# A change to a kernel

A Trainium2 kernel in Tile. Each change is traced through the code before it is run; then its result is given, and at the end why.

## The inputs

From the reference program:

~~~python
D_MODEL = 1024
BATCH = 1
SEQ = 512
DEPTH = 1
N_META = 16
POOL_WIDTH = D_MODEL
POOL_GROUPS = 4
POOL_GROUP_DIM = POOL_WIDTH // POOL_GROUPS
POOL_WINDOWS = (2, 4, 8, 16)
SSM_EXPAND = 2
D_INNER = SSM_EXPAND * D_MODEL
SSM_HEAD_DIM = 64
SSM_HEADS = D_INNER // SSM_HEAD_DIM
SSM_GROUPS = 8
HEADS_PER_GROUP = SSM_HEADS // SSM_GROUPS
D_STATE = 128
CONV_WIDTH = 4
CHUNK = 128
D_XBC = D_INNER + 2 * SSM_GROUPS * D_STATE
D_FF = 4 * D_MODEL
N_BRANCHES = 2
EPS = 1e-5
OFF_POOL = 0
OFF_Z = OFF_POOL + POOL_WIDTH
OFF_XBC = OFF_Z + D_INNER
OFF_DT = OFF_XBC + D_XBC
OFF_GATE = OFF_DT + SSM_HEADS
IN_COLS = OFF_GATE + N_BRANCHES * D_MODEL
kernel_name = "hybrid_pool_ssd_gated_parallel"
_drawn_inputs = setup_inputs
def setup_inputs(seed: int = 0) -> dict:
    key = jax.random.key(seed)
    ks = jax.random.split(key, 24)
    f32 = jnp.float32
    nrm = lambda k, shape, s: jax.random.normal(k, shape, f32) * s
    dt_init = jnp.exp(jax.random.uniform(ks[9], (DEPTH, SSM_HEADS), f32, np.log(1e-3), np.log(1e-1)))
    return {
        "x": nrm(ks[0], (BATCH, SEQ, D_MODEL), 1.0),
        "meta_tokens": nrm(ks[1], (N_META, D_MODEL), 1.0),
        "mix_norm_w": 1.0 + nrm(ks[2], (DEPTH, D_MODEL), 0.02),
        "w_in": nrm(ks[3], (DEPTH, D_MODEL, IN_COLS), D_MODEL ** -0.5),
        "b_gate": nrm(ks[4], (DEPTH, N_BRANCHES * D_MODEL), 0.02),
        "pool_w_group": nrm(ks[5], (DEPTH, POOL_GROUPS, POOL_GROUP_DIM, POOL_GROUP_DIM), POOL_GROUP_DIM ** -0.5),
        "pool_scale": 1.0 + nrm(ks[6], (DEPTH, POOL_WIDTH), 0.02),
        "w_pool_up": nrm(ks[7], (DEPTH, POOL_WIDTH, D_MODEL), POOL_WIDTH ** -0.5),
        "conv_w": nrm(ks[8], (DEPTH, CONV_WIDTH, D_XBC), CONV_WIDTH ** -0.5),
        "conv_b": nrm(ks[10], (DEPTH, D_XBC), 0.02),
        "dt_bias": dt_init + jnp.log(-jnp.expm1(-dt_init)),
        "a_log": jnp.log(jax.random.uniform(ks[11], (DEPTH, SSM_HEADS), f32, 1.0, 16.0)),
        "d_skip": 1.0 + nrm(ks[12], (DEPTH, SSM_HEADS), 0.02),
        "ssd_norm_w": 1.0 + nrm(ks[13], (DEPTH, D_INNER), 0.02),
        "w_ssd_out": nrm(ks[14], (DEPTH, D_INNER, D_MODEL), D_INNER ** -0.5),
        "w_o": nrm(ks[15], (DEPTH, D_MODEL, D_MODEL), D_MODEL ** -0.5),
        "mlp_norm_w": 1.0 + nrm(ks[16], (DEPTH, D_MODEL), 0.02),
        "w_ff1": nrm(ks[17], (DEPTH, D_MODEL, D_FF), D_MODEL ** -0.5),
        "w_ff2": nrm(ks[18], (DEPTH, D_FF, D_MODEL), 0.5 * D_FF ** -0.5),
        "final_norm_w": 1.0 + nrm(ks[19], (D_MODEL,), 0.02),
    }
def setup_inputs(seed=0):
    import zlib
    import numpy as np
    out = dict(_drawn_inputs(seed))
    spreads = {}
    factors = {'mix_norm_w': 3.344,
     'b_gate': 8.0,
     'pool_scale': 6.852,
     'conv_b': 24.968,
     'd_skip': 64.0,
     'ssd_norm_w': 48.392,
     'mlp_norm_w': 16.776,
     'final_norm_w': 8.091}
    for name, (base, spread) in spreads.items():
        noise = np.random.default_rng([zlib.crc32(name.encode()), seed]).standard_normal(out[name].shape)
        drawn = base * np.exp(spread * noise) if base else spread * noise
        out[name] = __import__('jax').numpy.asarray(drawn.astype(out[name].dtype))
    for name, factor in factors.items():
        out[name] = (out[name] * factor).astype(out[name].dtype)
    return out
~~~

## The kernel

This version passes the check below. Parts that the changes do not touch are left out, as marked.

~~~python
from contextlib import ExitStack, nullcontext
import numpy as np
import concourse.bass as bass
from concourse import mybir
from concourse._compat import with_exitstack
from concourse.masks import make_identity
F32 = mybir.dt.float32
F32R = mybir.dt.float32r
AF = mybir.ActivationFunctionType
ALU = mybir.AluOpType
P = 128
D = 1024
SEQ = 512
NM = 16
L = SEQ + NM
HALF = L // 2
NK = D // P
G = 8
R = 4
HEADS = 32
DI = 2048
FF = 4096
EPS = 1e-5
WIN = (2, 4, 8, 16)
OFF_Z = 1024
OFF_XBC = 3072
OFF_DT = 7168
OFF_GATE = 7200
V_MIX, V_BG, V_PS, V_CW, V_CB, V_DS, V_SN, V_MN, V_DTB, V_AL = (
    0, 8, 24, 32, 160, 192, 208, 224, 232, 233)
V_N = 234
GATES_FIRST = 4
GATE_AT = {1: 4, 2: 5, 3: 6}
POOL_ORDER = (3, 2, 1, 0)
MERGE = (0, 4, 1, 5, 2, 6, 3, 7)
WO_ORDER = [(q, i) for q in ("b11", "b12", "b22") for i in range(2)]
WARM = 9
SKIP = 8
TN = (L - SKIP) // 2
SUMS_AT = (1, 2, 3, 5)
@with_exitstack
def kernel_body(ctx: ExitStack, tc, xT, x, w, vec, fnw, out):
    nc = tc.nc
    act, dve, pe, pool = nc.scalar, nc.vector, nc.tensor, nc.gpsimd
    const = ctx.enter_context(tc.tile_pool(name="const", bufs=1, side="left"))
    wp = ctx.enter_context(tc.tile_pool(name="wp", bufs=4, side="left"))
    dram = ctx.enter_context(tc.tile_pool(name="dram", bufs=1, space=bass.MemoryType.DRAM))
    psa = ctx.enter_context(tc.tile_pool(name="psa", bufs=2, space=bass.MemoryType.PSUM))
    psb = ctx.enter_context(tc.tile_pool(name="psb", bufs=4, space=bass.MemoryType.PSUM))
    nblk = [0]
    def block_tiles():
        b = nblk[0]
        nblk[0] += 1
        return (b, wp.tile([P, 1024], F32, tag="raw", name=f"raw{b}", bufs=3),
                wp.tile([P, 1024], F32R, tag="whi", name=f"whi{b}"),
                wp.tile([P, 1024], F32R, tag="wlo", name=f"wlo{b}"))
    def block_load(t, c):
        nc.sync.dma_start(t[1][:, c], w[t[0], :, c])
    def block_part(t, c):
        block_load(t, c)
        block_split(t, c)
    def block_split(t, c):
        b, raw, hi, lo = t
        act.copy(hi[:, c], raw[:, c])
        dve.tensor_tensor(lo[:, c], raw[:, c], hi[:, c].bitcast(F32), op=ALU.subtract)
    def block():
        t = block_tiles()
        block_part(t, slice(0, 1024))
        return t[2:]
    def raw_block():
        b = nblk[0]
        nblk[0] += 1
        t = wp.tile([P, 1024], F32, tag="raw", name=f"raw{b}", bufs=3)
        nc.sync.dma_start(t, w[b])
        return t
    def split_form(src, c, name):
        hi = wp.tile([P, 1024], F32R, tag="whi", name=f"whi{name}")
        lo = wp.tile([P, 1024], F32R, tag="wlo", name=f"wlo{name}")
        act.copy(hi[:, c], src[:, c])
        dve.tensor_tensor(lo[:, c], src[:, c], hi[:, c].bitcast(F32), op=ALU.subtract)
        return hi, lo
    def units():
        while True:
            hi, lo = block()
            for j in range(NK):
                yield hi[:, j * P : (j + 1) * P], lo[:, j * P : (j + 1) * P]
    def mm3s(ps, pairs, first=True, last=True):
        for n, ((ah, al), (bh, bl)) in enumerate(pairs):
            pe.matmul(ps, ah, bh, start=first and n == 0, stop=False)
            pe.matmul(ps, ah, bl, start=False, stop=False)
        for n, ((ah, al), (bh, bl)) in enumerate(pairs):
            pe.matmul(ps, al, bh, start=False, stop=last and n == len(pairs) - 1)
    ident = const.tile([P, P], F32, name="ident")
    make_identity(nc, ident)
    ones_r = const.tile([P, P], F32R, name="ones_r")
    ones_f = const.tile([P, P], F32, name="ones_f")
    dve.memset(ones_f, 1.0)
    dve.tensor_copy(ones_r, ones_f)
    tri = const.tile([P, P], F32, name="tri")
    pool.affine_select(out=tri, in_=ones_f, compare_op=ALU.is_ge, fill=0.0, base=0,
                       pattern=[[1, P]], channel_multiplier=-1)
    sel = const.tile([P, 2, P], F32, name="sel")
    dve.tensor_copy(sel[:, 0, :], ident[:, P - 1 : P].to_broadcast([P, P]))
    dve.tensor_copy(sel[:, 1, :], ident[:, NM - 1 : NM].to_broadcast([P, P]))
    eps = const.tile([P, 1], F32, name="eps")
    dve.memset(eps, EPS)
    vs = const.tile([P, V_N], F32, name="vs")
    nc.scalar.dma_start(vs, vec)
    def col(off, i, n=P):
        return vs[:n, off + i : off + i + 1]
    dtok = const.tile([P, 2, 4, HEADS], F32, name="dtok")
    dtm = const.tile([NM, 2, HEADS], F32, name="dtm")
    dec = const.tile([P, 4, HEADS], F32, name="dec")
    cdec = const.tile([P, 4, HEADS], F32, name="cdec")
    decm = const.tile([NM, HEADS], F32, name="decm")
    u_stack = ExitStack()
    up = u_stack.enter_context(tc.tile_pool(name="up", bufs=1, side="left"))
    uh = [up.tile([P, 64 + SEQ], F32R, name=f"uh{k}")[:, 64 - NM :] for k in range(NK)]
    ul = [up.tile([P, 64 + SEQ], F32R, name=f"ul{k}")[:, 64 - NM :] for k in range(NK)]
    gc_stack = ExitStack()
    gc = gc_stack.enter_context(tc.tile_pool(name="gc", bufs=2, side="left", reuse_waits="tile"))
    m1p = ctx.enter_context(tc.tile_pool(name="m1p", bufs=1, side="right", reuse_waits="tile"))
    m1 = [m1p.tile([P, SEQ], F32, tag=f"m1_{d}", name=f"m1_{d}") for d in range(NK)]
    def psum2(name):
        return psa.tile([P, 1024], F32, tag="mm", name=name)
    def psum1(name):
        return psb.tile([P, 512], F32, tag="s", name=name)
    def proj_step(outs, k, wblk, rhs):
        wh, wl = (t[:, k * P : (k + 1) * P] for t in wblk)
        for o, c in outs:
            pe.matmul(o, wh, rhs[0][k][:, c], start=k == 0, stop=False)
            pe.matmul(o, wh, rhs[1][k][:, c], start=False, stop=False)
        for o, c in outs:
            pe.matmul(o, wl, rhs[0][k][:, c], start=False, stop=k == NK - 1)
    def proj(outs, wblk, rhs):
        for part in range(2):
            for k in range(NK):
                wt = wblk[part][:, k * P : (k + 1) * P]
                for o, c in outs:
                    pe.matmul(o, wt, rhs[0][k][:, c], start=part == 0 and k == 0, stop=part == 1 and k == NK - 1)
                    if part == 0:
                        pe.matmul(o, wt, rhs[1][k][:, c], start=False, stop=False)
    def wide(ps, skip=0):
        h = (L - skip) // 2
        runs = [(ps[:, 512 - h : 512], slice(skip, skip + h)),
                (ps[:, 512 : 512 + h], slice(skip + h, L))]
        return runs, ps[:, 512 - h : 512 + h]
    def narrow(ps):
        return [(ps, slice(NM, L))]
    pre_stack = ExitStack()
    pre = pre_stack.enter_context(tc.tile_pool(name="pre", bufs=1, side="right"))
    xt = [pre.tile([P, L], F32, name=f"xt{k}") for k in range(NK)]
    xh = [pre.tile([P, 64 + SEQ], F32R, name=f"xh{k}")[:, 64 - NM :] for k in range(NK)]
    xl = [pre.tile([P, 64 + SEQ], F32R, name=f"xl{k}")[:, 64 - NM :] for k in range(NK)]
    pre.tile([P, 24], F32, name="x_pad")
    rsb = pre.tile([P, L], F32, name="rsb")
    q = pre.tile([P, L], F32, name="q")
    X, U = (xh, xl), (uh, ul)
    H = HEADS
    HF = (slice(0, HALF), slice(HALF, L))
# ... lines 161 to 165 left out
    wdt = pre.tile([P, NK, H], F32, name="wdt")
    wB, wC = block_tiles(), block_tiles()
    e32 = pre.tile([P, 2 * H], F32, name="e32")[:, :H]
# ... lines 169 to 174 left out
    def x_load(k):
        nc.sync.dma_start(xt[k], xT[:, k, :])
    def x_split(k):
        act.activation(xh[k], xt[k], AF.Copy, scale=col(V_MIX, k))
        dve.scalar_tensor_tensor(xl[k], xt[k], col(V_MIX, k), xh[k].bitcast(F32),
                                 op0=ALU.mult, op1=ALU.subtract)
    def dt_step(kb):
        for i, run in enumerate(HF):
            for c in range(4):
                k = kb + c
                pe.matmul(pdt[i][c * H : (c + 1) * H, :HALF], wdt[:, k, :], xt[k][:, run],
                          start=kb == 0, stop=kb == 4, skip_group_check=True)
    def bc_step(k):
        proj_step(runsB, k, wB[2:], X)
        proj_step(runsC, k, wC[2:], X)
# ... lines 190 to 200 left out
    def square(k):
        if k == 0:
            act.activation(q, xt[k], AF.Square)
        else:
            s = pre.tile([P, L], F32, tag="sq", name=f"sq{k}", bufs=2)
            act.activation(s, xt[k], AF.Square)
            dve.tensor_tensor(q, q, s, op=ALU.add)
# ... lines 208 to 221 left out
    dts_ = pre.tile([P, L], F32, name="dtp")
# ... lines 223 to 225 left out
    for o, n, at in ((0, P, lambda c: NM + c * P), (P, NM, lambda c: 0)):
# ... lines 227 to 230 left out
    def col_sums(name, qt, n2, tags, bufs=1):
        qh = n2.tile(list(qt.shape), F32R, tag=tags[0], name=f"qh{name}", bufs=bufs)
        ql = n2.tile(list(qt.shape), F32R, tag=tags[1], name=f"ql{name}", bufs=bufs)
        act.copy(qh, qt)
        dve.tensor_tensor(ql, qt, qh.bitcast(F32), op=ALU.subtract)
        return qh, ql
    NT = L // 6
# ... lines 238 to 240 left out
    rs = pre.tile([NT, 6], F32, name="rs")
    rsh = pre.tile([NT, 6], F32R, name="rsh")
    rsl = pre.tile([NT, 6], F32R, name="rsl")
# ... lines 244 to 248 left out
    for t, name in ((rsh, "dgh"), (rsl, "dgl")):
        d = pre.tile([NT, 6, NT], F32R, tag="sq", name=name, bufs=2)
# ... lines 251 to 261 left out
    dp = dts.enter_context(tc.tile_pool(name="dp", bufs=1, side="right"))
    W = P + NM
    def dtile(name):
        return dp.tile([P, W], F32, name=name)
# ... lines 266 to 272 left out
    ea = dp.tile([P, 1], F32, name="ea")
# ... lines 274 to 288 left out
    acs_d = dram.tile([H, SEQ], F32, name="acs_d")
# ... lines 290 to 307 left out
    u_d = [dram.tile([P, 2 * TN], F32, name=f"u_d{k}") for k in range(NK)]
    def norm_u():
        for k in range(NK):
            dve.scalar_tensor_tensor(xt[k], xt[k], col(V_MIX, k), rsb, op0=ALU.mult, op1=ALU.mult)
            nc.gpsimd.dma_start(u_d[k], xt[k][:, SKIP:])
            act.copy(uh[k], xt[k])
            dve.tensor_tensor(ul[k], xt[k], uh[k].bitcast(F32), op=ALU.subtract)
    def conv(dst, src, ct):
        n = dst.shape[-1]
        e = src.shape[-1] - n
        act.activation(dst, src[:, e:], AF.Identity, bias=col(V_CB, ct), scale=col(V_CW, ct * 4 + 3))
        for j in range(1, 4):
            o = max(0, j - e)
            dve.scalar_tensor_tensor(dst[:, o:], src[:, e + o - j : e + n - j],
                                     col(V_CW, ct * 4 + 3 - j), dst[:, o:], op0=ALU.mult, op1=ALU.add)
        act.activation(dst, dst, AF.Silu)
    def group_tiles(g):
        xc = gc.tile([P, 2, L], F32, tag="xc", name=f"xc{g}")
        bt = gc.tile([P, L], F32, tag="bt", name=f"bt{g}")
        ct = gc.tile([P, SEQ], F32, tag="ct", name=f"ct{g}")
        zt = gc.tile([P, 2, SEQ], F32, tag="zt", name=f"zt{g}", bufs=1)
        return xc, bt, ct, zt
    def first_raw(name, ps, skip):
        r = pre.tile([P, L - skip], F32, tag="raw0", name=f"raw0_{name}", bufs=4)
        act.copy(r, ps)
        dve.tensor_tensor(r, r, rsb[:, skip:], op=ALU.mult)
        return r
    def group_proj(g, cur, gate=None):
        first = g == 0
        xc, bt, ct, zt = cur
# ... lines 338 to 349 left out
        ps = psum2(f"pz{g}")
# ... lines 351 to 361 left out
        yield
    def bc(ap, n):
        return ap.unsqueeze(len(ap.shape)).to_broadcast(list(ap.shape) + [n])
    def ssd(g, cur):
        xc, bt, ct, zt = cur
        hs = slice(R * g, R * g + R)
# ... lines 368 to 370 left out
        abc = gs.tile([P, R, SEQ], F32, tag="abc", name=f"abc{g}")
        abc_load[g] = nc.gpsimd.dma_start(abc, acs_d[hs, :].partition_broadcast(P))
        xdt = gs.tile([P, 4, R, 64], F32, tag="xdt", name=f"xdt{g}")
        xdtm = gs.tile([NM, R, 64], F32, tag="xdtm", name=f"xdtm{g}")
        btok = gs.tile([P, 3, P], F32, tag="btok", name=f"btok{g}")
        btm = gs.tile([NM, P], F32, tag="btm", name=f"btm{g}")
        ptb = psum1(f"ptb{g}")
        for c in range(3):
            pe.transpose(ptb[:, c * P : (c + 1) * P], bt[:, tok(c)], ident)
        pe.transpose(ptb[:NM, 3 * P :], bt[:, :NM], ident)
        act.copy(btok.rearrange("p c n -> p (c n)"), ptb[:, : 3 * P])
        act.copy(btm, ptb[:NM, 3 * P :])
        pm = psum1(f"ptm{g}")
        for i in range(2):
            pe.transpose(pm[:NM, i * P : (i + 1) * P], xc[:, i, :NM], ident)
        dve.tensor_tensor(xdtm, pm[:NM, :256].rearrange("p (r d) -> p r d", r=R),
                          bc(dtm[:, 0, hs], 64), op=ALU.mult)
        for b in range(2):
            pt = psum1(f"ptx{g}_{b}")
            for c in range(2):
                for i in range(2):
                    o = c * 256 + i * P
                    pe.transpose(pt[:, o : o + P], xc[:, i, tok(2 * b + c)], ident)
            dve.tensor_tensor(xdt[:, 2 * b : 2 * b + 2, :, :],
                              pt.rearrange("p (c r d) -> p c r d", c=2, r=R),
                              bc(dtok[:, 0, 2 * b : 2 * b + 2, hs], 64), op=ALU.mult)
        xdd = gs.tile([P, 3, R, 64], F32, tag="xdd", name=f"xdd{g}")
        xddm = gs.tile([NM, R, 64], F32, tag="xddm", name=f"xddm{g}")
        dve.tensor_tensor(xddm, xdtm, bc(decm[:, hs], 64), op=ALU.mult)
        dve.tensor_tensor(xdd, xdt[:, :3, :, :], bc(dec[:, :3, hs], 64), op=ALU.mult)
        eb = gs.tile([P, 2, SEQ], F32, tag="eb", name=f"eb{g}")
        ap = abc.rearrange("p (i j) l -> p i j l", j=2)
        for j in range(2):
            js = slice(64 * j, 64 * j + 64)
            act.activation(eb[js, :, :], ap[js, :, j, :], AF.Exp)
        dm = abc.rearrange("p r (c l) -> p r c l", c=4)
        for r in range(R):
            for c in range(4):
                if r < 2:
                    act.activation(dm[:, r, c, :], dm[:, r, c, :], AF.Relu, scale=-1.0,
                                   bias=dtok[:, 1, c, R * g + r : R * g + r + 1])
                else:
                    dve.tensor_scalar(dm[:, r, c, :], dm[:, r, c, :], dtok[:, 1, c, R * g + r : R * g + r + 1],
                                      0.0, op0=ALU.subtract, op1=ALU.min)
        def decay():
            act.activation(abc[:, :2], abc[:, :2], AF.Exp, scale=-1.0)
            return act.activation(abc[:, 2:], abc[:, 2:], AF.Exp)
# ... lines 418 to 423 left out
        cbm = gs.tile([P, 4, P], F32, tag="cbm", name=f"cbm{g}")
        dve.tensor_tensor(cbm, pc.rearrange("p (c l) -> p c l", c=4),
                          tri.unsqueeze(1).to_broadcast([P, 4, P]), op=ALU.mult)
        st = [gs.tile([P, R, 64], F32, tag=f"st{c}", name=f"st{c}_{g}") for c in range(4)]
# ... lines 428 to 433 left out
        y_first[g] = st0 = act.copy(flat(st[0]), pv[0])
# ... lines 435 to 440 left out
        masked[g] = dve.tensor_tensor(dm, dm, cbm.unsqueeze(1).to_broadcast([P, R, 4, P]), op=ALU.mult)
        yield
        yt = gs.tile([P, 2, SEQ], F32, tag="yt", name=f"yt{g}")
# ... lines 444 to 461 left out
        sq = gs.tile([P, 2, SEQ], F32, tag="eb", name=f"sqg{g}")
        squared[g] = act.activation(sq, yt, AF.Square)
# ... lines 464 to 469 left out
        rs = gs.tile([P, SEQ], F32, tag="cbm", name=f"rs{g}")
        act.activation(rs, pn, AF.Sqrt, bias=eps, scale=1.0 / 256)
        for c in range(4):
            dve.reciprocal(rs[:, ctok(c)], rs[:, ctok(c)])
        yield
        for i in range(2):
            y = yt[:, i, :]
            dve.scalar_tensor_tensor(y, y, col(V_SN, 2 * g + i), rs, op0=ALU.mult, op1=ALU.mult)
            yh = yp.tile([P, SEQ], F32R, tag="yh", name=f"yh{g}_{i}")
            yl = yp.tile([P, SEQ], F32R, tag="yl", name=f"yl{g}_{i}")
            act.copy(yh, y)
            dve.tensor_tensor(yl, y, yh.bitcast(F32), op=ALU.subtract)
            ys.append((yh, yl))
        yield
    done, abc_load, masked, y_first, squared = {}, {}, {}, {}, {}
    def weave(a, b, n):
        end = object()
        a = [a]
        while a or b:
            for s in [a] + [b] * n:
                if s and next(s[0], end) is end:
                    s.pop(0)
    def gate_pool(d, first=False):
        ps = psum2(f"pgp{d}")[:, :SEQ]
        proj(narrow(ps), block(), X if first else U)
        if first:
            dve.tensor_tensor(m1[d], ps, rsb[:, NM:], op=ALU.mult)
        act.activation(m1[d], m1[d] if first else ps, AF.Sigmoid, bias=col(V_BG, d))
# ... lines 498 to 506 left out
    gs = gc_stack.enter_context(tc.tile_pool(name="gs", bufs=1, side="left", reuse_waits="tile"))
    yp = ctx.enter_context(tc.tile_pool(name="yp", bufs=8, side="right", reuse_waits="tile"))
    acc_stack = ExitStack()
    accp = acc_stack.enter_context(tc.tile_pool(name="accp", bufs=1, side="right", reuse_waits="tile"))
    acc = [accp.tile([P, SEQ], F32, tag=f"acc{d}", name=f"acc{d}") for d in range(NK)]
    ys = []
    def ssd_out(d, ps, ks):
        wh, wl = block()
        cs = [slice(n * P, (n + 1) * P) for n in range(len(ks))]
        mm3s(ps, [((wh[:, c], wl[:, c]), ys[k]) for c, k in zip(cs, ks)])
    def out_half():
        for dd in range(4):
            ps = psum2(f"pso{dd}")
            for i in range(2):
                ssd_out(2 * dd + i, ps[:, i * SEQ : (i + 1) * SEQ], range(8))
                act.copy(acc[2 * dd + i], ps[:, i * SEQ : (i + 1) * SEQ])
                yield
    def out_part():
        un = units()
        for d in range(NK):
            ps = psum2(f"psp{d}")[:, :SEQ]
            mm3s(ps, [(next(un), ys[k]) for k in range(8, 14)])
            dve.tensor_tensor(acc[d], acc[d], ps, op=ALU.add)
            yield
    ts_stack = ExitStack()
    tsp = ts_stack.enter_context(tc.tile_pool(name="tsp", bufs=1, side="right", reuse_waits="tile"))
    t_d = {(n, p, k): dram.tile([P, 2 * TN], F32R, name=f"t_d{n}{p}{k}")
           for n in ("13", "42") for p in "hl" for k in range(4)}
    one, two = slice(0, TN), slice(TN, 2 * TN)
    def sums_of_u(k, g):
        a, b = (tsp.tile([P, 2 * TN], F32, tag=t, name=f"{t}{k}") for t in ("ua", "ub"))
        with tc.issue_after(abc_load[g].ins):
            for t, kk in ((a, k), (b, k + 4)):
                nc.gpsimd.dma_start(t, u_d[kk])
# ... lines 541 to 547 left out
        for src, n in ((a, "13"), (b, "42")):
            hi, lo = (tsp.tile([P, 2 * TN], F32R, tag=f"t{p}", name=f"t{p}{n}{k}") for p in "hl")
# ... lines 550 to 557 left out
    for g in range(G):
# ... lines 559 to 562 left out
        if g in SUMS_AT:
            fill.append(sums_of_u(SUMS_AT.index(g), g))
        weave(ssd(g, cur), fill, 2 if g == 4 else 1)
        cur = nxt
    gc_stack.close()
    ts_stack.close()
    gp_stack = ExitStack()
    gtp = gp_stack.enter_context(tc.tile_pool(name="gtp", bufs=2, side="left", reuse_waits="tile"))
    pool_stack = ExitStack()
    gp = pool_stack.enter_context(tc.tile_pool(name="gp", bufs=2, side="left", reuse_waits="tile"))
    tf = pool_stack.enter_context(tc.tile_pool(name="tf", bufs=1, side="left", reuse_waits="tile"))
    yps, last = {}, {}
    def pool_tile(t):
        win = WIN[t // 2]
        ps = psum2(f"pp{t}")
        skip = min(NM - win, NM - 4)
        runs, view = wide(ps, skip)
        proj(runs, block(), U)
        u = gp.tile([P, L], F32, tag="pu", name=f"pu{t}")
        act.copy(u[:, skip:], view)
        return averaged(t, u)
    def averaged(t, u):
        win = WIN[t // 2]
        s, wdt, lo_ = u, 1, min(NM - win, NM - 4)
        while wdt < win:
            o = gp.tile([P, L], F32, tag="pw", name=f"pw{t}_{wdt}")
            lo2 = lo_ + wdt
            dve.tensor_tensor(o[:, lo2:], s[:, lo2:], s[:, lo_ : L - wdt], op=ALU.add)
            s, lo_, wdt = o, lo2, 2 * wdt
        dve.scalar_tensor_tensor(s[:, NM:], s[:, NM:], 1.0 / win, u[:, NM:],
                                 op0=ALU.mult, op1=ALU.subtract)
        ph = gp.tile([P, SEQ], F32R, tag="ph", name=f"ph{t}", bufs=3)
        pl_ = gp.tile([P, SEQ], F32R, tag="pl", name=f"pl{t}", bufs=3)
        act.copy(ph, s[:, NM:])
        dve.tensor_tensor(pl_, s[:, NM:], ph.bitcast(F32), op=ALU.subtract)
        return ph, pl_
    def pool_pair(p):
        a1, a2 = raw_block(), raw_block()
        sm = tf.tile([P, 1024], F32, tag="sm", name=f"sm{p}")
        h1, h2, both = slice(0, 512), slice(512, 1024), slice(0, 1024)
        fa = split_form(a1, both, f"A{p}")
        dve.tensor_tensor(sm[:, h1], a2[:, h1], a2[:, h2], op=ALU.add)
        dve.tensor_tensor(sm[:, h2], sm[:, h1], a1[:, h1], op=ALU.subtract)
        fs = split_form(sm, both, f"S{p}")
        dve.tensor_tensor(a1[:, h1], a1[:, h1], a2[:, h1], op=ALU.subtract)
        dve.tensor_tensor(a1[:, h2], a1[:, h2], sm[:, h2], op=ALU.subtract)
        fd = split_form(a1, both, f"D{p}")
        fb = split_form(a2, h2, f"B{p}")
        r1, r2 = (gp.tile([P, L], F32, tag="pu", name=f"pu{2 * p + i}") for i in range(2))
        x = psum2(f"pxx{p}")[:, :TN]
        y, z = (psum1(f"p{i}{p}")[:, :TN] for i in "yz")
        c1, c2 = slice(SKIP, SKIP + TN), slice(SKIP + TN, L)
        u1, u2 = (lambda k: (uh[k][:, c1], ul[k][:, c1])), (lambda k: (uh[k][:, c2], ul[k][:, c2]))
        form = lambda n, c: lambda k: (T[n, "h", k][:, c], T[n, "l", k][:, c])
        def product(*a):
            with tc.issue_after(last[p].ins) if p in last else nullcontext():
                multiply(*a)
        def multiply(ps, wf, c, f, start, stop, k0=0):
            for low in range(2):
                for k in range(4):
                    wt = wf[low][:, 512 * c + k * P : 512 * c + (k + 1) * P]
                    bh, bl = f(k0 + k)
                    last[p] = pe.matmul(ps, wt, bh, start=start and not low and k == 0,
                                        stop=stop and low == 1 and k == 3, skip_group_check=True)
                    if not low:
                        pe.matmul(ps, wt, bl, start=False, stop=False, skip_group_check=True)
        product(x, fa, 0, u1, True, False)
        act.copy(r1[:, c1], x)
        product(y, fa, 1, u1, True, True, 4)
        dve.tensor_tensor(r1[:, c1], r1[:, c1], y, op=ALU.add)
        product(x, fs, 1, form("42", two), False, False)
        act.copy(r1[:, c2], x)
        product(z, fs, 0, form("13", one), True, False)
        act.copy(r2[:, c2], z)
        product(x, fd, 0, form("13", two), False, False)
        dve.tensor_tensor(r2[:, c2], r2[:, c2], x, op=ALU.add)
        product(z, fd, 1, u2, False, True, 4)
        dve.tensor_tensor(r1[:, c2], r1[:, c2], z, op=ALU.add)
        first = averaged(2 * p, r1)
        product(x, fb, 1, form("42", one), False, True)
        act.copy(r2[:, c1], x)
        return [first, averaged(2 * p + 1, r2)]
    def pool_mix(gi, pooled, wgb):
        ps = [psum1(f"pg{gi}_{j}") for j in range(2)]
        wh, wl = wgb
        for j in range(2):
            os = [(gi % 2) * 512 + k * 256 + j * P for k in range(2)]
            mm3s(ps[j], [((wh[:, o : o + P], wl[:, o : o + P]), pooled[k]) for k, o in enumerate(os)])
        for j in range(2):
            t = 2 * gi + j
            h = yp.tile([P, SEQ], F32R, tag="yh", name=f"yph{t}")
            l = yp.tile([P, SEQ], F32R, tag="yl", name=f"ypl{t}")
            act.activation(h, ps[j], AF.Copy, scale=col(V_PS, t))
            dve.scalar_tensor_tensor(l, ps[j], col(V_PS, t), h.bitcast(F32),
                                     op0=ALU.mult, op1=ALU.subtract)
            yps[t] = (h, l)
    def gate_ssd(d):
        ps = psum1(f"pgs{d}")
        proj(narrow(ps), block(), U)
        gt = gtp.tile([P, SEQ], F32, tag="gt", name=f"gs{d}")
        act.activation(gt, ps, AF.Sigmoid, bias=col(V_BG, NK + d))
        return gt
    T = {i: tf.tile([P, 2 * TN], F32R, name="t{}{}{}".format(*i)) for i in t_d}
    for i, t in T.items():
        nc.gpsimd.dma_start(t, t_d[i])
    pend = [pool_tile(2 * POOL_ORDER[0] + i) for i in range(2)]
    un = units()
    for d in range(NK):
        ps = psum2(f"psl{d}")[:, :SEQ]
        mm3s(ps, [(next(un), ys[k]) for k in (14, 15)])
        dve.tensor_tensor(acc[d], acc[d], ps, op=ALU.add)
    wgb = block()
    gate_pool(NK - 1)
    for n, gi in enumerate(POOL_ORDER):
        if n == 0:
            pool_mix(gi, pend, wgb)
            nxt = pool_pair(POOL_ORDER[1])
            continue
        pend, nxt = nxt, pool_pair(POOL_ORDER[n + 1]) if n < 3 else None
        if n == 2:
            wgb = block()
        if n == 3:
            gts = [gate_ssd(MERGE[0])]
        with tc.issue_after(last[POOL_ORDER[n + 1]].ins) if n < 3 else nullcontext():
            pool_mix(gi, pend, wgb)
    pool_stack.close()
    wo_stack = ExitStack()
    wop = wo_stack.enter_context(tc.tile_pool(name="wop", bufs=1, side="right", reuse_waits="tile"))
    mg_stack = ExitStack()
    mgp = mg_stack.enter_context(tc.tile_pool(name="mgp", bufs=1, side="right", reuse_waits="tile"))
    T1, T2 = slice(0, 256), slice(256, 512)
    F = {}
    def halves(names, src, hi, lo, cs):
        act.copy(hi[:, cs], src)
        dve.tensor_tensor(lo[:, cs], src, hi[:, cs].bitcast(F32), op=ALU.subtract)
        for n, name in enumerate(names):
            c = slice(cs.start + 256 * n, cs.start + 256 * (n + 1))
            F[name] = (hi[:, c], lo[:, c])
    a1h = [mgp.tile([P, SEQ], F32R, name=f"a1h{i}") for i in range(2)]
    a1l = mgp.tile([P, SEQ], F32R, name="a1l")
    def factor11(k, lo):
        hi = a1h[k // 2][:, 256 * (k % 2) : 256 * (k % 2) + 256]
        halves([("A11", k)], acc[k][:, T1], hi, lo, T1)
    def lows(k):
        if k == 0:
            return [mgp.tile([P, SEQ], F32R, name=f"l0_{i}") for i in range(3)]
        return [p.tile([P, SEQ], F32R, tag=f"{t}{d}", name=f"l{k}_{t}{d}")
                for p, t in ((m1p, "m1_"), (accp, "acc")) for d in (k - 1, k + 3)]
    def factors(d):
# ... lines 712 to 725 left out
        for names, t, name, lo in ((("S1", "S2"), s12, "sa", ls[0]), (("A12", "A22"), a2, "a2", ls[1]),
                                   (("S4", "S3"), s43, "sb", ls[2])):
            hi = mgp.tile([P, SEQ], F32R, name=f"{name}h{k}")
            halves([(n, k) for n in names], t, hi, lo, slice(0, SEQ))
    woq = {}
    def wo_load(name, i, pool=wop):
        b = nblk[0]
        nblk[0] += 1
        t = pool.tile([P, 1024], F32, name=f"wo{name}_{i}")
        nc.sync.dma_start(t, w[b])
        woq[name, i] = t
    def split(src):
        hi = wp.tile([P, 1024], F32R, tag="whi", name=f"shi{nsplit[0]}")
        lo = wp.tile([P, 1024], F32R, tag="wlo", name=f"slo{nsplit[0]}")
        nsplit[0] += 1
        act.copy(hi, src)
        dve.tensor_tensor(lo, src, hi.bitcast(F32), op=ALU.subtract)
        return hi, lo
    nsplit = [0]
    def wo_sum(o, a, b):
        for i in range(2):
            dve.tensor_tensor(woq[o, i], woq[a, i], woq[b, i], op=ALU.add)
    ks = [2 * gi + i for gi in POOL_ORDER for i in range(2)]
# ... lines 749 to 754 left out
        ps = psum2(f"pup{d}")[:, :SEQ]
# ... lines 756 to 760 left out
        dve.tensor_tensor(acc[d], acc[d], gts[n], op=ALU.mult)
        dve.tensor_tensor(m1[d], m1[d], ps, op=ALU.mult)
        dve.tensor_tensor(acc[d], acc[d], m1[d], op=ALU.add)
# ... lines 764 to 766 left out
    hp_ = ctx.enter_context(tc.tile_pool(name="hp", bufs=1, side="left", reuse_waits="tile"))
    ht = hp_.tile([P, 4, D], F32, name="ht")
    ssum = hp_.tile([P, 4, 2], F32, name="ssum")
    fw = hp_.tile([P, D], F32, name="fw")
# ... lines 771 to 774 left out
    wo2p = wo2_stack.enter_context(tc.tile_pool(name="wo2p", bufs=1, side="left", reuse_waits="tile"))
    for i in range(2):
        wo_load("b21", i, wo2p)
    vh = [yp.tile([P, SEQ], F32R, tag="yh", name=f"vh{k}") for k in range(NK)]
    vl = [yp.tile([P, SEQ], F32R, tag="yl", name=f"vl{k}") for k in range(NK)]
    def wo_prod(ps, name, wts, start, stop, ts=(0, 1)):
        for low in range(2):
            for t in ts:
                for b, wt in enumerate(wts):
                    for k2 in range(2):
                        k = 2 * b + k2
                        ah, al = (h[:, t * P : (t + 1) * P] for h in F[name, k])
                        m = wt[low][:, k2 * 512 : (k2 + 1) * 512]
                        pe.matmul(ps[t], ah, m, start=bool(start and not low and k == 0), stop=bool(stop and low and k == 3),
                                  skip_group_check=True)
                        if not low:
                            pe.matmul(ps[t], al, m, start=False, stop=False, skip_group_check=True)
    def onto(T, half, pst, op, t=None):
        cs = slice(half * 512, (half + 1) * 512)
        if t is None:
            o = ht[:, 2 * T : 2 * T + 2, cs]
            src = pst.rearrange("p (t d) -> p t d", t=2)
        else:
            o, src = ht[:, 2 * T + t, cs], pst
        dve.tensor_tensor(o, o, src, op=op)
    ADD, SUB = ALU.add, ALU.subtract
    junk = m1[3]
    def square_sums(T, half):
        cs = slice(half * 512, (half + 1) * 512)
        for t in (2 * T, 2 * T + 1):
            act.activation(junk, ht[:, t, cs], AF.Square, accum_out=ssum[:, t, half : half + 1])
    def turn(pts, T, half, ts=(0, 1)):
        for kk in range(4):
            k = 4 * half + kk
            for t in ts:
                o = (kk % 2) * 256 + t * P
                pe.transpose(pts[kk // 2][:, o : o + P], ht[:, 2 * T + t, k * P : (k + 1) * P], ident)
    def turned(pts, T, half):
        for kk in range(4):
            k = 4 * half + kk
            src = pts[kk // 2][:, (kk % 2) * 256 : (kk % 2) * 256 + 256]
            o = slice(256 * T, 256 * T + 256)
            act.activation(vh[k][:, o], src, AF.Copy, scale=col(V_MN, k))
            dve.scalar_tensor_tensor(vl[k][:, o], src, col(V_MN, k), vh[k][:, o].bitcast(F32),
                                     op0=ALU.mult, op1=ALU.subtract)
    def banks(name):
        return [psum1(f"{name}{i}") for i in range(2)]
    def wo_split(name):
        return [split(woq[name, i]) for i in range(2)]
# ... lines 824 to 870 left out
    def ff1_begin(c, f):
        wh, wl = block()
        return psum1(f"pf{c}_{f}"), wh, wl
    def ff1_part(p, ks, first, last):
        ps, wh, wl = p
        cs = [slice(k * P, (k + 1) * P) for k in ks]
        mm3s(ps, [((wh[:, c], wl[:, c]), (vh[k], vl[k])) for c, k in zip(cs, ks)], first, last)
# ... lines 878 to 890 left out
    tmp = ctx.enter_context(tc.tile_pool(name="tmp", bufs=1, side="left", reuse_waits="tile"))
    hid = ctx.enter_context(tc.tile_pool(name="hid", bufs=2, side="right", reuse_waits="tile"))
    fa = ctx.enter_context(tc.tile_pool(name="fa", bufs=1, side="right"))
    qp = ctx.enter_context(tc.tile_pool(name="qp", bufs=6, side="left", reuse_waits="tile"))
    m2 = fa.tile([P, 4], F32, name="m2")
    be = fa.tile([P, 4], F32, name="be")
    fs = fa.tile([P, 4, 3], F32, name="fs")
    A12, A22, A11, S1, S2, S4, S3 = range(7)
    NC = 8
    rel = {}
    def quarter(tag):
        b = nblk[0]
        nblk[0] += 1
        t = qp.tile([P, 1024], F32, tag="quarter", name=f"{tag}{b}")
        nc.sync.dma_start(t, w[b])
        return t
    def ff1_tile(c, f):
# ... lines 908 to 913 left out
        if f == 0:
            rel[c] = tmp.tile([P, 2, 4, 256], F32, tag="relu", name=f"r{c}")
# ... lines 916 to 922 left out
        hh = hid.tile([P, 2, 7, 256], F32R, tag="hh", name=f"hh{c}")
        hl = hid.tile([P, 2, 7, 256], F32R, tag="hl", name=f"hl{c}")
# ... lines 925 to 931 left out
        s = tmp.tile([P, 2, 4, 256], F32, tag="sums", name=f"s{c}")
# ... lines 933 to 938 left out
        rel[c] = (hh, hl)
    def prod(ps, c, seg, wt, first, last, ts=(0, 1)):
        hh, hl = rel[c]
        for low in range(2):
            for t in ts:
                st = slice(t * P, (t + 1) * P)
                for p in range(2):
                    m = wt[low][:, p * 512 : (p + 1) * 512]
                    pe.matmul(ps[t], hh[:, p, seg, st], m, start=bool(first and not low and p == 0),
                              stop=bool(last and low and p == 1), skip_group_check=True)
                    if not low:
                        pe.matmul(ps[t], hl[:, p, seg, st], m, start=False, stop=False, skip_group_check=True)
# ... lines 951 to 954 left out
    def sum_of(a, b, name, out=None):
        t = out if out is not None else qp.tile([P, 1024], F32, tag="quarter", name=name)
        dve.tensor_tensor(t, a, b, op=ADD)
        return t
    def squares(t, c, n):
        act.activation(junk[:, : c.stop - c.start], ht[:, t, c], AF.Square, accum_out=fs[:, t, n : n + 1])
    outs = {}
    def finish(t, n):
        rt = fa.tile([P, 2], F32, name=f"rt{t}")
# ... lines 964 to 979 left out
    dve.tensor_tensor(be, m2, m2, op=ALU.mult)
    dve.tensor_scalar(be, be, EPS, None, op0=ALU.mult)
    for t in range(4):
        dve.tensor_scalar(ht[:, t, :], ht[:, t, :], m2[:, t : t + 1], None, op0=ALU.mult)
    def filler():
        if order:
            ff1_tile(*order.pop(0))
# ... lines 987 to 1021 left out
    for t in range(4):
        T, st = t // 2, slice((t % 2) * P, (t % 2 + 1) * P)
        n = 0
        for half in range(2):
            parts = [(0, 512)] if half == 0 or t < 3 else [(0, 256), (256, 256)]
            for a, m in parts:
# ... lines 1028 to 1043 left out
                if t not in outs:
                    outs[t] = tmp.tile([P, D], F32, tag=("relu", "sums")[t % 2], name=f"out{t}")
# ... lines 1046 to 1049 left out
def _weight_blocks(i):
    w_in, w_g, w_up = i["w_in"][0], i["pool_w_group"][0], i["w_pool_up"][0]
    w_so, w_o, f1, f2 = i["w_ssd_out"][0], i["w_o"][0], i["w_ff1"][0], i["w_ff2"][0]
    blocks = []
    def cols(m, c):
        a = m[:, c : c + P]
        return a.reshape(NK, P, P).transpose(1, 0, 2).reshape(P, NK * P)
    def put(b):
        blocks.append(b)
    wdt = w_in[:, OFF_DT : OFF_DT + HEADS].reshape(NK, P, HEADS).transpose(1, 0, 2).reshape(P, NK * HEADS)
    put(np.concatenate([wdt, np.zeros((P, 1024 - NK * HEADS), wdt.dtype)], 1))
    def group(g, gate_d=None):
        for t in (16 + g, 24 + g, 2 * g, 2 * g + 1):
            put(cols(w_in, OFF_XBC + t * P))
        if gate_d is not None:
            gate(gate_d)
        for j in range(2):
            put(cols(w_in, OFF_Z + (2 * g + j) * P))
    def wg(b):
        put(w_g[2 * b : 2 * b + 2].reshape(2, 2, P, 256).transpose(2, 0, 1, 3).reshape(P, 1024))
    def gate(d):
        put(cols(w_in, OFF_GATE + d * P))
    def pieces(ks):
        u = [w_so[k * P : (k + 1) * P, d * P : (d + 1) * P] for d in range(NK) for k in ks]
        return [np.concatenate(u[j : j + NK], 1) for j in range(0, len(u), NK)]
    group(0)
    for d in range(GATES_FIRST):
        gate(d)
    for g in range(G - 1):
        if g == 4:
            for d in range(NK):
                put(cols(w_so[:D], d * P))
        group(g + 1, GATE_AT.get(g))
    blocks += pieces(range(8, 14))
    for t in range(2):
        put(cols(w_in, (2 * POOL_ORDER[0] + t) * P))
    blocks += pieces((14, 15))
    wg(POOL_ORDER[0] // 2)
    gate(NK - 1)
    for n in range(4):
        for k in ((1, 2) if n == 0 else (n + 2,) if n == 1 else ()):
            for i in range(2):
                put(cols(w_in, (2 * POOL_ORDER[k] + i) * P))
        if n == 3:
            gate(NK + MERGE[0])
        if n == 2:
            wg(POOL_ORDER[n] // 2)
    def wo(name, i):
        put(rows(w_o, 2 * (name[1] == "2") + i, int(name[2] == "2")))
    def rows(m, k2, half):
        a = m[k2 * 2 * P : (k2 + 1) * 2 * P, half * 512 : (half + 1) * 512]
        return a.reshape(2, P, 512).transpose(1, 0, 2).reshape(P, 1024)
# ... lines 1102 to 1109 left out
    def quarter(c, k, half):
        a = [f2[(4 * c + 2 * p + k) * P : (4 * c + 2 * p + k + 1) * P, half * 512 : (half + 1) * 512]
             for p in range(2)]
        return np.concatenate(a, 1)
    def quarters(c):
        for k, half in ((1, 0), (1, 1), (0, 1), (0, 0)):
            put(quarter(c, k, half))
    ff = list(range(32))
    def ff1():
        if ff:
            put(cols(f1, ff.pop(0) * P))
# ... lines 1121 to 1127 left out
def _vectors(i):
    c = lambda a: a.reshape(-1, P).T
    cw = i["conv_w"][0]
    parts = [
        c(i["mix_norm_w"][0]), c(i["b_gate"][0]), c(i["pool_scale"][0]),
        cw.T.reshape(32, P, 4).transpose(1, 0, 2).reshape(P, 128),
        c(i["conv_b"][0]), c(np.repeat(i["d_skip"][0], 64)), c(i["ssd_norm_w"][0]),
        c(i["mlp_norm_w"][0]),
        np.tile(i["dt_bias"][0], P // HEADS)[:, None], np.tile(i["a_log"][0], P // HEADS)[:, None],
    ]
    return np.ascontiguousarray(np.concatenate(parts, 1))
def kernel(**inputs):
# ... lines 1140 to 1153 left out
    args = [nc.dram_tensor(n, a.shape, mybir.dt.from_np(a.dtype), kind="ExternalInput").ap()
            for n, a in arrays.items()]
    args.append(nc.dram_tensor("out_dram", (SEQ, D), F32, kind="ExternalOutput").ap())
# ... lines 1157 to 1161 left out
~~~

## The check

Each version is built for the chip and then run in the instruction-level simulator with its race detector on. The run must end, and the outputs must be finite and agree with the reference within bounds. A version can fail by a data race, a semaphore race, a deadlock, NaN or inf, wrong values, a read of memory that it has not written, or a refusal by the build. The simulator fills memory that was never written with NaN and refuses most reads of bytes that still belong to an earlier tile. Tile gives a tile its slot at its first write; tiles of one tag take their slots in the order in which the code first writes them, while other ready work may be reordered; a deadlock over slots is found when the kernel is built.

## Change 1, to the kernel above

~~~diff
--- before.py
+++ after.py
@@ -38,6 +38,8 @@
 SKIP = 8
 TN = (L - SKIP) // 2
 SUMS_AT = (1, 2, 3, 5)
+PARTS = ([(d, range(8, 12)) for d in range(2)] + [(d, range(12, 14)) for d in range(2)]
+         + [(d, range(8, 14)) for d in range(2, NK)])
 @with_exitstack
 def kernel_body(ctx: ExitStack, tc, xT, x, w, vec, fnw, out):
     nc = tc.nc
@@ -379,7 +381,7 @@
             pe.transpose(ptb[:, c * P : (c + 1) * P], bt[:, tok(c)], ident)
         pe.transpose(ptb[:NM, 3 * P :], bt[:, :NM], ident)
         act.copy(btok.rearrange("p c n -> p (c n)"), ptb[:, : 3 * P])
-        act.copy(btm, ptb[:NM, 3 * P :])
+        b_meta[g] = act.copy(btm, ptb[:NM, 3 * P :])
         pm = psum1(f"ptm{g}")
         for i in range(2):
             pe.transpose(pm[:NM, i * P : (i + 1) * P], xc[:, i, :NM], ident)
@@ -397,7 +399,7 @@
         xdd = gs.tile([P, 3, R, 64], F32, tag="xdd", name=f"xdd{g}")
         xddm = gs.tile([NM, R, 64], F32, tag="xddm", name=f"xddm{g}")
         dve.tensor_tensor(xddm, xdtm, bc(decm[:, hs], 64), op=ALU.mult)
-        dve.tensor_tensor(xdd, xdt[:, :3, :, :], bc(dec[:, :3, hs], 64), op=ALU.mult)
+        x_decayed[g] = dve.tensor_tensor(xdd, xdt[:, :3, :, :], bc(dec[:, :3, hs], 64), op=ALU.mult)
         eb = gs.tile([P, 2, SEQ], F32, tag="eb", name=f"eb{g}")
         ap = abc.rearrange("p (i j) l -> p i j l", j=2)
         for j in range(2):
@@ -481,7 +483,7 @@
             dve.tensor_tensor(yl, y, yh.bitcast(F32), op=ALU.subtract)
             ys.append((yh, yl))
         yield
-    done, abc_load, masked, y_first, squared = {}, {}, {}, {}, {}
+    done, abc_load, masked, y_first, squared, b_meta, x_decayed = {}, {}, {}, {}, {}, {}, {}
     def weave(a, b, n):
         end = object()
         a = [a]
@@ -522,11 +524,24 @@
                 act.copy(acc[2 * dd + i], ps[:, i * SEQ : (i + 1) * SEQ])
                 yield
     def out_part():
-        un = units()
-        for d in range(NK):
-            ps = psum2(f"psp{d}")[:, :SEQ]
-            mm3s(ps, [(next(un), ys[k]) for k in range(8, 14)])
-            dve.tensor_tensor(acc[d], acc[d], ps, op=ALU.add)
+        def pieces():
+            for n in range(6):
+                t = block_tiles()
+                block_load(t, slice(0, 1024))
+                with tc.issue_after(b_meta[G - 1].ins) if n == 1 else nullcontext():
+                    act.copy(t[2], t[1])
+                with tc.issue_after(x_decayed[G - 1].ins) if n == 1 else nullcontext():
+                    dve.tensor_tensor(t[3], t[1], t[2].bitcast(F32), op=ALU.subtract)
+                for j in range(NK):
+                    c = slice(j * P, (j + 1) * P)
+                    yield t[2][:, c], t[3][:, c]
+        un, ps = pieces(), {}
+        for d, ks in PARTS:
+            if d not in ps:
+                ps[d] = psum2(f"psp{d}")[:, :SEQ]
+            mm3s(ps[d], [(next(un), ys[k]) for k in ks], ks[0] == 8, ks[-1] == 13)
+            if ks[-1] == 13:
+                dve.tensor_tensor(acc[d], acc[d], ps[d], op=ALU.add)
             yield
     ts_stack = ExitStack()
     tsp = ts_stack.enter_context(tc.tile_pool(name="tsp", bufs=1, side="right", reuse_waits="tile"))
@@ -571,7 +586,7 @@
     pool_stack = ExitStack()
     gp = pool_stack.enter_context(tc.tile_pool(name="gp", bufs=2, side="left", reuse_waits="tile"))
     tf = pool_stack.enter_context(tc.tile_pool(name="tf", bufs=1, side="left", reuse_waits="tile"))
-    yps, last = {}, {}
+    yps, last, copied = {}, {}, {}
     def pool_tile(t):
         win = WIN[t // 2]
         ps = psum2(f"pp{t}")
@@ -591,9 +606,12 @@
             s, lo_, wdt = o, lo2, 2 * wdt
         dve.scalar_tensor_tensor(s[:, NM:], s[:, NM:], 1.0 / win, u[:, NM:],
                                  op0=ALU.mult, op1=ALU.subtract)
+        return t, s
+    def pooled_halves(t, s, copied=None):
         ph = gp.tile([P, SEQ], F32R, tag="ph", name=f"ph{t}", bufs=3)
         pl_ = gp.tile([P, SEQ], F32R, tag="pl", name=f"pl{t}", bufs=3)
-        act.copy(ph, s[:, NM:])
+        with tc.issue_after(copied.ins) if copied is not None else nullcontext():
+            act.copy(ph, s[:, NM:])
         dve.tensor_tensor(pl_, s[:, NM:], ph.bitcast(F32), op=ALU.subtract)
         return ph, pl_
     def pool_pair(p):
@@ -633,7 +651,7 @@
         product(x, fs, 1, form("42", two), False, False)
         act.copy(r1[:, c2], x)
         product(z, fs, 0, form("13", one), True, False)
-        act.copy(r2[:, c2], z)
+        copied[p] = act.copy(r2[:, c2], z)
         product(x, fd, 0, form("13", two), False, False)
         dve.tensor_tensor(r2[:, c2], r2[:, c2], x, op=ALU.add)
         product(z, fd, 1, u2, False, True, 4)
@@ -665,7 +683,7 @@
     T = {i: tf.tile([P, 2 * TN], F32R, name="t{}{}{}".format(*i)) for i in t_d}
     for i, t in T.items():
         nc.gpsimd.dma_start(t, t_d[i])
-    pend = [pool_tile(2 * POOL_ORDER[0] + i) for i in range(2)]
+    pend = [pooled_halves(*pool_tile(2 * POOL_ORDER[0] + i)) for i in range(2)]
     un = units()
     for d in range(NK):
         ps = psum2(f"psl{d}")[:, :SEQ]
@@ -683,6 +701,7 @@
             wgb = block()
         if n == 3:
             gts = [gate_ssd(MERGE[0])]
+        pend = [pooled_halves(*a, copied[POOL_ORDER[n + 1]] if n < 3 else None) for a in pend]
         with tc.issue_after(last[POOL_ORDER[n + 1]].ins) if n < 3 else nullcontext():
             pool_mix(gi, pend, wgb)
     pool_stack.close()
@@ -1069,8 +1088,8 @@
         put(w_g[2 * b : 2 * b + 2].reshape(2, 2, P, 256).transpose(2, 0, 1, 3).reshape(P, 1024))
     def gate(d):
         put(cols(w_in, OFF_GATE + d * P))
-    def pieces(ks):
-        u = [w_so[k * P : (k + 1) * P, d * P : (d + 1) * P] for d in range(NK) for k in ks]
+    def pieces(parts):
+        u = [w_so[k * P : (k + 1) * P, d * P : (d + 1) * P] for d, ks in parts for k in ks]
         return [np.concatenate(u[j : j + NK], 1) for j in range(0, len(u), NK)]
     group(0)
     for d in range(GATES_FIRST):
@@ -1080,10 +1099,10 @@
             for d in range(NK):
                 put(cols(w_so[:D], d * P))
         group(g + 1, GATE_AT.get(g))
-    blocks += pieces(range(8, 14))
+    blocks += pieces(PARTS)
     for t in range(2):
         put(cols(w_in, (2 * POOL_ORDER[0] + t) * P))
-    blocks += pieces((14, 15))
+    blocks += pieces([(d, (14, 15)) for d in range(NK)])
     wg(POOL_ORDER[0] // 2)
     gate(NK - 1)
     for n in range(4):
~~~

### Trace

1. The diff, hunk by hunk.
 - Module level: new list `PARTS`, which splits d = 0 and 1 into ks 8..11 and 12..13. It feeds both kernel and host.
 - `ssd`: the `btm` copy (ACT) is kept as `b_meta[g]`, and the `xdd` product (DVE) as `x_decayed[g]`. Two dicts are declared.
 - `out_part`: a local `pieces()` generator replaces `units()` (tags `raw`, `whi`, `wlo`), block 1 is split under two `issue_after` blocks, and two `psp` tiles (tag `mm`) are open together.
 - `copied` dict is added.
 - `averaged` now returns `t, s`. New `pooled_halves` writes `ph`/`pl_` (bufs=3) and reads `s` (tag `pw`, pool default bufs=2).
 - `pool_pair`: the copy `act.copy(r2[:, c2], z)` is recorded as `copied[p]`.
 - Caller lines: `pend` for the first pair, and `pend = [pooled_halves(...)]` in the loop.
 - `_weight_blocks`: `pieces(parts)` with two new calls.

2. Weight layout. Units in `PARTS`: 2·4 + 2·2 + 6·6 = 48, so 6 blocks, as before (8·6 = 48). The host iterates `for d, ks in parts for k in ks`, and the kernel takes `next(un)` in the same nesting. The second call gives 8·2 = 16 units, 2 blocks, with the same contents as before. `for n in range(6)` yields exactly 48 units. `NK` is defined above `PARTS`. The block numbering is unchanged, so each unit meets its own `ys[k]`.

3. Accumulation flags in `out_part`.
 - Trip 1 is (0, 8..11): `ks[0] == 8` True, `ks[-1] == 13` False, so start is set and stop is not.
 - Trip 2 is (1, 8..11), the same on `psp1`.
 - Trip 3 is (0, 12..13): no start, stop on the last matmul, then the add into `acc[0]`.
 - Trip 5 is (2, 8..13): start and stop in one trip. The last is d = 7, likewise.
 Could the start on `psp1` clear the bits of `psp0`? The Trainium skill's PSUM page says that a first matmul clears bits only in its own 2 KiB bank. The two tiles are separate two-bank slots, so `psp0` keeps its bits and trip 3 adds.

4. Does holding both `mm` slots lock up? `psp0` is freed by trip 3, which needs block 1, `ys[12]` and `ys[13]`. Those `ys` entries come from group 6, because `ys.append` runs twice per group, and the old first trip already read them. A `psum2` request inside the unseen lines of `ssd` (partly left out) would wait for `psp0`, while trip 3's matmuls are ready work that does not depend on it. The printed lines show no cycle.

5. The `issue_after` pair in `pieces()`. Block 1 is reached at unit 8, in trip 3. By then `weave` has run several steps of `ssd(7)`, and `b_meta[7]` and `x_decayed[7]` are set before its first printed `yield`. The engines agree: an ACT copy behind an ACT copy, a DVE subtraction behind a DVE product. Neither `btm` nor `xdd` reads a `whi` tile or a `psp` tile, and `ptb` and `ptx` use tag `s`. Nothing comes back to block 1, so this place closes.

6. First pair of the pool. `pooled_halves(*pool_tile(...))` runs for t = 6 completely before t = 7, so `s` is read directly after it is made. Order and lifetimes are as before the change.

7. `pool_pair(2)`, called at n = 0. WIN[2] = 8, so `while wdt < win` runs for wdt = 1, 2, 4 and makes three `pw` tiles per call.
 - `averaged(4, r1)`: `pw4_1` takes slot A. `pw4_2` takes slot B and reads `pw4_1`, which then frees A. `pw4_4` takes A and reads `pw4_2`, which then frees B. The returned `s` is `pw4_4`.
 - Before the change, `ph` and `pl_` of t = 4 were written here, and `pw4_4` was freed by them alone.
 - Now its last readers are `act.copy(ph, s[:, NM:])` and the `pl_` subtraction in `pooled_halves`, traced only at n = 1.
 - `averaged(5, r2)`: `pw5_1` takes B, reading `pu5`. `pw5_2` reads `pw5_1`, so B is live, and A still holds `pw4_4`.
 Question: can `pw5_2` get a slot? Only when `pooled_halves` for t = 4 has read `pw4_4`. That reading is later in the code, but could be pulled forward as ready work if nothing holds it back.

8. What holds that reading back? At n = 1, `pend, nxt = nxt, pool_pair(POOL_ORDER[n + 1])` traces `pool_pair(1)`. After it comes `pooled_halves(*a, copied[POOL_ORDER[n + 1]] ...)` with POOL_ORDER[2] = 1. Inside, `with tc.issue_after(copied.ins)` wraps the `ph` copy. Both are on ACT, so the edge applies: the `ph4` copy may be issued only after `copied[1] = act.copy(r2[:, c2], z)` of pair 1.

9. What does `copied[1]` need? It is the first write of `pu3`, tag `pu`, bufs=2. The order of first writes in `pu` is pu6, pu7, pu4, pu5, pu2, pu3.
 - `pu4` is freed when the final `scalar_tensor_tensor` of `averaged(4, ...)` has read `u[:, NM:]`. That is reachable, and `pu2` takes its slot.
 - `pu3` then needs `pu5` or `pu2` to be freed.
 - `pu5` is read last by the final operation of `averaged(5, r2)`, on `pw5_4`, whose input is `pw5_2`. That tile is the blocked one.
 - `pu2` is read last by `averaged(2, r1)`, whose `pw2_1` and `pw2_2` come behind `pw5_2` in the first-write order of tag `pw`. It is blocked too.

10. The cycle, closed: `pw5_2` waits for the slot of `pw4_4`. That slot waits for the `ph4` copy, the `ph4` copy for `copied[1]`, `copied[1]` for a `pu` slot, and that slot for `pw5_4`, which waits for `pw5_2`. Could another schedule avoid it? The order within a tag is fixed, the `issue_after` edge is hard, and a release depends on every accessor. No reordering removes a link. `ph` with bufs=3 and `z` with tag `s` do not enter.

11. Other pairs, briefly. Pair 1 (win 4) makes two `pw` tiles per call, so the held `s` of t = 2 also blocks `pw3_2`, with the same edge to `copied[0]`. Pair 0 (win 2) makes one tile per call and fits, and at n = 3 `copied` is None. Pair 2 is reached first.

12. Weighing. Layout, flags, the two open banks and the `out_part` edges come out sound on the printed lines. The deferred `pooled_halves` keeps a `pw` tile alive across the following `averaged`, and its edge to `copied` of the next pair closes a wait cycle through `pw` and `pu`. It needs no timing and is independent of data, so the forecast is that slot allocation during the build finds a deadlock before anything runs.

Verdict before the run: it deadlocks (chance of passing: 4 in 100).

### Result

The version deadlocked.

~~~text
DeadlockException: Deadlock detected!
Tile pw5_2_5222 (needed by I-5223, InstTensorTensor from kernel.py::605) is waiting for a slot of tag 'pw' of pool 'gp' (bufs=2); all of that tag's slots are held by pw4_4_5204, pw5_1_5220.
Tile raw83_5552 (needed by I-5555, InstDMACopy from kernel.py::60) is waiting for a slot of tag 'raw' of pool 'wp' (bufs=3); all of that tag's slots are held by raw80_5388, raw81_5390, raw82_5515.
Tile pu3_5253 (needed by I-5308, InstTensorCopy from kernel.py::654) is waiting for a slot of tag 'pu' of pool 'gp' (bufs=2); all of that tag's slots are held by pu2_5252, pu5_5118.
Tile whiS0_5399 (needed by I-5401, InstTensorCopy from kernel.py::81) is waiting for a slot of tag 'whi' of pool 'wp' (bufs=4); all of that tag's slots are held by whi74_5033, whiA0_5393, whiB1_5248, whiD1_5244.
If the tiles on a line above must be live at the same time, raise bufs= for their tag or give some of them another tag.
  line 1176, in kernel: with tile.TileContext(nc) as tc:
~~~

## Trying a fix

Steps 7 to 10 found this: pw5_2 waits while pw4_4 and pw5_1 hold both `pw` slots, and pu3 waits while pu2 and pu5 hold `pu`. A repair must supply a third `pw` slot; sooner conversion would undo the deferral.

~~~diff
--- before.py
+++ after.py
@@ -601,5 +601,5 @@
         s, wdt, lo_ = u, 1, min(NM - win, NM - 4)
         while wdt < win:
-            o = gp.tile([P, L], F32, tag="pw", name=f"pw{t}_{wdt}")
+            o = gp.tile([P, L], F32, tag="pw", name=f"pw{t}_{wdt}", bufs=3)
             lo2 = lo_ + wdt
             dve.tensor_tensor(o[:, lo2:], s[:, lo2:], s[:, lo_ : L - wdt], op=ALU.add)
~~~

With pw4_4 held, pw5_1 and pw5_2 use the other slots and pw5_4 reuses the first, so pu5 is freed and `copied[1]` can run. Pair 1 needs three slots likewise. The cost is 2112 bytes per partition. Printed tiles sum to about 218 KB in the pool phase, below about 220 KB in the final phase, so space likely suffices. Left-out tiles and shifted `tf` overlaps remain risks. Chance of passing: 87 in 100.

The patched version passed the check.

The run confirms that a third `pw` slot removes the deadlock, that space suffices and that the outputs agree; the patched version was not run on a chip. The patch cures the fault, adds no ordering and keeps the whole change, for 2112 more bytes per partition. "A repair must supply a third `pw` slot" is too strict: a separate tag for the tile that `averaged` returns would also lift the hold, though this was not run.

## Why change 1 failed

The deciding rules are the fixed order of first writes within a tag, stated with the check, and the hard `issue_after` edge, which the code sets. A slot is handed on only after the last access of its tile. Before the change `averaged` wrote `ph` and `pl_` itself, with no such edge, so the last `pw` tile was read at once and two slots were enough.

On a chip. The build stops while the instructions are being ordered, so no program exists and nothing reaches a chip.

The trace in hindsight. The forecast was right, and steps 7 to 10 decided it. Recounted: 48 units in 6 blocks, 16 in 2, three `pw` tiles per call at window 8, two at window 4, one at window 2.

Step 4 leaned on unseen lines of `ssd`, and step 5's count of `weave` steps on the left-out lines that put `out_part` into `fill`. The message names no `psp` tile, and the patched version keeps `PARTS`, both open banks and the `out_part` edges, so those doubts close for the check. Step 11's second cycle, in pair 1, was never reached; the third slot removes it too.

To carry over. When a change defers the last read of a tile past later allocations and ties it, with `issue_after` or any other dependency, to an instruction that first-writes another tile, count the live tiles of both tags in first-write order and follow what each slot's release waits for.
